# A change to a kernel

A Trainium2 kernel in Tile. Each change is traced through the code before it is run; then its result is given, and at the end why.

## The inputs

From the reference program:

~~~python
D_MODEL = 1024
BATCH = 1
SEQ = 1024
DEPTH = 2
DEC_BATCH = 1
DEC_SEQ = 2048
PAST_LEN = 128
N_EVEN = (DEPTH + 1) // 2
N_ODD = DEPTH // 2
EPS = 1e-6
F32 = jnp.float32
S5_WIDTH = D_MODEL // 2
S5_GROUP = 16
S5_GROUPS = S5_WIDTH // S5_GROUP
S5_STATE = 64
DT_MIN = 1e-3
DT_MAX = 1e-1
RW_WIDTH = D_MODEL // 2
RW_HEAD = 64
RW_HEADS = RW_WIDTH // RW_HEAD
RW_LORA_W = 64
RW_LORA_A = 64
RW_LN_EPS = 64e-5
RW_SHIFTED = 3 * RW_WIDTH + RW_LORA_W + RW_LORA_A
EVEN_IN = 2 * S5_WIDTH + RW_SHIFTED + RW_WIDTH
EVEN_MIX = S5_WIDTH + RW_WIDTH
AT_HEADS = 16
AT_KV_HEADS = 4
AT_GROUP = AT_HEADS // AT_KV_HEADS
AT_HEAD_DIM = D_MODEL // AT_HEADS
AT_WINDOW = 128
AT_BLOCK = 128
AT_WIDTH = AT_HEADS * AT_HEAD_DIM
AT_KV_WIDTH = AT_KV_HEADS * AT_HEAD_DIM
ODD_IN = 2 * AT_WIDTH + 2 * AT_KV_WIDTH
NEG_INF = -1e30
kernel_name = "hybrid_s5_rwkv7_swa_encoder"
~~~

The reference program's inputs, by name, type and shape:

~~~text
x_prompt: float32 [1, 1024, 1024]
x_sample: float32 [1, 2048, 1024]
ev_norm: float32 [1, 1024]
ev_w_in: float32 [1, 1024, 3200]
s5_a_re: float32 [1, 2, 32, 64]
s5_a_im: float32 [1, 2, 32, 64]
s5_log_dt: float32 [1, 2, 32]
s5_b_re: float32 [1, 2, 32, 64, 16]
s5_b_im: float32 [1, 2, 32, 64, 16]
s5_c_re: float32 [1, 2, 32, 16, 64]
s5_c_im: float32 [1, 2, 32, 16, 64]
s5_d: float32 [1, 512]
s5_glu_w: float32 [1, 512, 512]
s5_glu_b: float32 [1, 512]
rw_mu: float32 [1, 1664]
rw_w0: float32 [1, 2, 512]
rw_w_up: float32 [1, 2, 64, 512]
rw_a0: float32 [1, 512]
rw_a_up: float32 [1, 64, 512]
rw_k_k: float32 [1, 512]
rw_k_a: float32 [1, 512]
rw_r_k: float32 [1, 8, 64]
rw_ln_g: float32 [1, 512]
rw_ln_b: float32 [1, 512]
ev_w_out: float32 [1, 1024, 1024]
od_norm: float32 [1, 1024]
od_w_in: float32 [1, 1024, 2560]
at_q_norm: float32 [1, 64]
at_k_norm: float32 [1, 64]
at_sink: float32 [1, 16]
od_w_out: float32 [1, 1024, 1024]
~~~

## The kernel

This version passes the check below. Parts that the changes do not touch are left out, as marked.

~~~python
import itertools
import math
from bisect import insort
from collections import deque
from contextlib import ExitStack, contextmanager
import concourse.bass as bass
import concourse.tile as tile
from concourse import mybir
from concourse.masks import make_identity
F32 = mybir.dt.float32
F32R = mybir.dt.float32r
I32 = mybir.dt.int32
AF = mybir.ActivationFunctionType
ALU = mybir.AluOpType
PSUM = bass.MemoryType.PSUM
DRAM = bass.MemoryType.DRAM
MULT, ADD, SUB, MAX, MIN = ALU.mult, ALU.add, ALU.subtract, ALU.max, ALU.min
P = 128
# ... lines 19 to 30 left out
        self.need, self.at = need, t
# ... lines 32 to 36 left out
        self.at = max(self.at, t)
# ... lines 38 to 60 left out
class Plan:
# ... lines 62 to 80 left out
    def run(self):
        while self.tasks:
            best = {}
            for task in sorted(self.tasks, key=lambda x: x[0]):
# ... lines 85 to 91 left out
                if eng == "PE":
                    cost, cols = cost
# ... lines 94 to 122 left out
class Arena:
# ... lines 124 to 143 left out
    def find(free, size, grain):
# ... lines 145 to 160 left out
        (*_, r, a), lo, b = best
# ... lines 162 to 169 left out
    def tile(self, shape, dtype, name):
        if name not in self.made:
            self.made[name] = self.pool.tile(shape, dtype, name=name)
        return self.made[name]
class Asked:
    def __init__(self, root):
        self.root, self.list = root, []
    def take(self, size):
        self.list.append(size)
        return 0, 0, size
class Buffers:
    def __init__(self, arenas, bufs):
        self.arenas, self.bufs, self.rings = arenas, bufs, {}
    def tile(self, shape, dtype, name, bufs=None):
        ring = self.rings.setdefault(name, [0])
        n = bufs or self.bufs
        at = ring[0] % n
        ring[0] += 1
        size = math.prod(shape[1:])
        arena = self.arenas.get(dtype, self.arenas[F32])
        if size <= 64 and dtype != F32R:
            arena = self.arenas.get("small", arena)
        if len(ring) <= at + 1:
            ring.append((arena, *arena.take(size)))
        _, r, lo, hi = ring[at + 1]
        assert lo + size <= hi, name
        t = arena.root[r][:shape[0], lo:lo + size]
        if t.dtype != dtype:
            t = t.bitcast(dtype)
        if len(shape) == 2:
            return t
        dims = [f"d{i}" for i in range(1, len(shape))]
        return t.rearrange(f"p ({' '.join(dims)}) -> p {' '.join(dims)}", **dict(zip(dims, shape[1:])))
class Program:
# ... lines 204 to 207 left out
    def __init__(self, kern, st, groups):
        self.tc = tc = kern.tc
        nc = tc.nc
        self.ops, self.group, self.rank, self.seen, self.sums, self.pools = [], 0, 0, {}, {}, []
        self.tensor, self.scalar, self.vector = Engine(self, "PE", nc.tensor), Engine(self, "ACT", nc.scalar), Engine(self, "DVE", nc.vector)
# ... lines 213 to 216 left out
        with tc.tile_pool(name="dry", bufs=1) as pool, tc.tile_pool(name="dryp", bufs=1, space=PSUM) as psum:
            roots = [pool.tile([P, 16384], F32, name="dry")], [psum.tile([P, 512], F32, name="dry")]
            for _, *phases in groups:
# ... lines 220 to 222 left out
                asked.append([x.list for x in (*self.sbuf.values(), self.psum[F32])])
# ... lines 224 to 227 left out
        self.sbuf = {x: Arena([pool.tile([P, n or 1], F32R if x == F32R else F32, name=f"sb{i}")], 1, n) for i, (x, n) in enumerate(zip(self.sbuf, need))}
        pool = st.enter_context(tc.tile_pool(name="ps", bufs=1, space=PSUM))
# ... lines 230 to 235 left out
    def run(self, phases):
        self.pools = []
        with ExitStack() as st:
            for self.rank, phase in enumerate(phases):
                phase(st)
    @contextmanager
    def tile_pool(self, name, bufs=1, space=None):
        pool = Buffers(self.psum if space == PSUM else self.sbuf, bufs)
        self.pools.append(pool)
        yield pool
    def record(self, phases, slack):
# ... lines 247 to 251 left out
        at = [0.0] * len(n)
        for i in range(first, len(self.ops)):
            o = self.ops[i]
            r = o[3]
            at[r] += (0.99 / n[r]) if len(n) > 1 else 0.0
            self.ops[i] = o[:3] + (self.group + at[r], o[4], slack)
        for pool in self.pools:
            for ring in pool.rings.values():
                for arena, r, lo, hi in ring[1:]:
                    used = self.seen.get(arena.root[r].tensor.name, [])
                    arena.give(r, lo, hi, max((self.ops[i][3] + i * 1e-7 for q, _, i in used if q[2] < hi and lo < q[3]), default=-1.0))
# ... lines 263 to 276 left out
    @staticmethod
    def cost(eng, op, out, ins, a, k):
        n = max(math.prod(x.shape[1:]) for x in [out] + ins)
        if eng == "PE":
            if op == "transpose":
                return 0.055 if ins[0].dtype == F32R else 0.107
            m, n = (math.prod(x.shape[1:]) for x in ins[:2])
            return n / 2400 if ins[0].dtype == F32R else max(n / 600, m / 600 if n > 32 else m / 1200)
        column = sum(x.shape != out.shape and math.prod(x.shape[1:]) == 1 for x in ins)
# ... lines 286 to 291 stand in the diff
            if ALU.pow in a or ALU.pow in k.values():
                return 0.29 + 0.165 * n
            return 0.035 + n / 1200 if op in ("memset", "iota", "affine_select") else 0.147 + n * 0.0021
        return math.prod(out.shape) * 4 / 360e3
    def note(self, eng, op, fn, a, k):
        if self.dry:
            return
        isap = lambda x: hasattr(x, "tensor") and hasattr(x, "ap")
        outs = [k[n] for n in ("out", "accum_out") if isap(k.get(n))]
        rest = list(a)
        if "out" not in k:
            outs.insert(0, rest.pop(0))
        ins = [x for x in rest if isap(x)] + [x for n, x in k.items() if n not in ("out", "accum_out") and isap(x)]
        me = len(self.ops)
        deps = set()
        for x, write in [(x, False) for x in ins] + [(x, True) for x in outs]:
# ... lines 308 to 312 left out
            for o in old:
                q, w, at = o
                if (w or write) and at != me and q[0] < r[1] and r[0] < q[1] and q[2] < r[3] and r[2] < q[3]:
                    deps.add(at)
                    if write and r[0] <= q[0] and q[1] <= r[1] and r[2] <= q[2] and q[3] <= r[3]:
                        continue
                keep.append(o)
            keep.append((r, write, me))
# ... lines 321 to 326 left out
        self.ops.append((eng, self.cost(eng, op, outs[-1] if outs[-1] is not k.get("accum_out") else outs[0], ins, a, k), deps, self.rank, lambda: fn(*a, **k)))
    def put(self):
        ops = self.ops
        after = [[] for _ in ops]
        left = [0] * len(ops)
        early = [0.0] * len(ops)
        for i, (_, _, deps, *_) in enumerate(ops):
            left[i] = len(deps)
            for d in deps:
                after[d].append(i)
        clock = dict.fromkeys(("PE", "ACT", "DVE", "POOL", "SP"), 0.0)
        ready = {e: [] for e in clock}
        for i, o in enumerate(ops):
# ... lines 340 to 380 left out
class Kern:
# ... lines 382 to 395 left out
    NTW, ZL, RL = 1, 0.3, 3
    NTT, NRK = 1, 2
# ... lines 398 to 401 left out
    def __init__(self, tc, ins, outs, seg=512):
        self.tc, self.nc, self.ins, self.seg = tc, tc.nc, ins, seg
        self.seqs = [(ins["x_prompt"][0], outs[0][0]), (ins["x_sample"][0], outs[1][0])]
        self.L = [x.shape[0] for x, _ in self.seqs]
    def consts(self, cp):
        nc = self.nc
        self.ident = cp.tile([P, P], F32, name="ident")
        make_identity(nc, self.ident)
# ... lines 410 to 423 left out
    def dense_pools(self, st, hbufs, wbufs):
        tc = self.tc
        self.xp = st.enter_context(tc.tile_pool(name="xp", bufs=4))
        self.sm = st.enter_context(tc.tile_pool(name="sm", bufs=6))
        self.hp = st.enter_context(tc.tile_pool(name="hp", bufs=hbufs))
        self.wp = st.enter_context(tc.tile_pool(name="wp", bufs=wbufs))
        self.pst = st.enter_context(tc.tile_pool(name="pst", bufs=2, space=PSUM))
        self.psm = st.enter_context(tc.tile_pool(name="psm", bufs=4, space=PSUM))
    def norm_rows(self, xt, out):
# ... lines 433 to 436 left out
        rs = self.sm.tile([P, 1], F32, name="rs")
        nc.gpsimd.tensor_tensor(rs, ss, self.mhalf[:, 0:1], ALU.pow)
        nc.vector.tensor_scalar(out, xt, rs[:, 0:1], None, MULT)
    def normed_T(self, x_dram, t0, T, gain, keep=None):
        nc = self.nc
        groups = []
        for g0 in range(0, T, 512):
# ... lines 444 to 454 left out
            for k in range(KT):
                pt = self.pst.tile([P, 512], F32, name="pt")
# ... lines 457 to 473 left out
    def weight(self, w_cols, scale=1.0):
# ... lines 475 to 478 left out
        at = 0
# ... lines 480 to 484 left out
        nc.scalar.activation(hi, raw, AF.Copy, scale=scale)
# ... lines 486 to 496 left out
        ps = self.psm.tile([P, 512], F32, name="acc")
# ... lines 498 to 502 left out
    def spill_tiles(self, dp):
        self.sp = []
        for s, L in enumerate(self.L):
# ... lines 506 to 512 left out
            t["ys"] = [dp.tile([8, 16, 8, L // 8], F32, name=f"ys{s}_{p}") for p in range(4)]
# ... lines 514 to 538 left out
    def input_u(self, st):
        nc, tc = self.nc, self.tc
        W = self.ins["ev_w_in"][0]
        cp = st.enter_context(tc.tile_pool(name="iuc", bufs=1))
# ... lines 543 to 546 left out
        for s, L in enumerate(self.L):
            t = self.sp[s]
            for t0 in range(0, L, 1024):
                T = min(1024, L - t0)
                us = [op.tile([P, 8, min(1024, max(self.L)) // 8], F32, name=f"u{p}")[:, :, :T // 8] for p in range(4)]
# ... lines 552 to 576 left out
    def input_rkv(self, st):
        nc, ins, tc = self.nc, self.ins, self.tc
        W = ins["ev_w_in"][0]
        cp = st.enter_context(tc.tile_pool(name="p1c", bufs=1))
        col = lambda n, v: self.column(cp, v, n)
# ... lines 582 to 598 left out
        self.sm = st.enter_context(tc.tile_pool(name="sm", bufs=4))
        self.hp = st.enter_context(tc.tile_pool(name="hp", bufs=1))
        self.wp = st.enter_context(tc.tile_pool(name="wp", bufs=2))
# ... lines 602 to 605 left out
        psx = st.enter_context(tc.tile_pool(name="psx", bufs=2, space=PSUM))
        SEGW = min(max(self.L), self.seg) + (P if max(self.L) > self.seg else 0)
        for s, L in enumerate(self.L):
            t = self.sp[s]
            for t0 in range(0, L, self.seg):
                T = min(self.seg, L - t0)
# ... lines 612 to 619 left out
                def shifted(cb, bi, out):
# ... lines 621 to 634 left out
                    lr = op.tile([P, SEGW], F32, name="lr")
# ... lines 636 to 644 left out
                for p in range(4):
# ... lines 646 to 649 left out
                        pa = psx.tile([P, 512], F32, name="px")
# ... lines 651 to 655 left out
                    pss = psx.tile([P, 512], F32, name="px")
# ... lines 657 to 662 left out
                    rb = op.tile([P, SEGW], F32, name="lr")[:, :w]
                    nc.vector.tensor_copy(rb.rearrange("t (m c) -> t m c", c=64), ri.unsqueeze(2).broadcast_to([P, 2 * nt, 64]))
                    for c, n in chunks:
                        pr = psx.tile([P, 512], F32, name="px")
# ... lines 667 to 684 left out
                        pv = psx.tile([P, 512], F32, name="px")
# ... lines 686 to 688 left out
                        pn = psx.tile([P, 512], F32, name="px")
# ... lines 690 to 694 left out
    def gates(self, plan, st):
        nc, tc = self.nc, self.tc
        wp = st.enter_context(tc.tile_pool(name="gw", bufs=1))
        hp = st.enter_context(tc.tile_pool(name="gh", bufs=self.GH))
        zp = st.enter_context(tc.tile_pool(name="gz", bufs=2))
        pp = st.enter_context(tc.tile_pool(name="gp", bufs=2, space=PSUM))
        tiles = [(name, s, i) for name in ("zr", "zs") for s, L in enumerate(self.L) for i in range(L // P)]
        half = len(tiles) // 2
# ... lines 703 to 708 left out
        def weight(name, b, *waits):
            t = yield "SP", (1, 1.46), *waits
            W = self.ins["ev_w_zr"] if name == "zr" else self.ins["ev_w_in"][0][:, ZS0:ZS0 + 512]
            nc.sync.dma_start(w[:, :, P * b:P * b + P], W[:, P * b:P * b + P].rearrange("(k p) c -> p k c", p=P))
            ready[name, b].mark(t)
        def activation(n):
            name, s, i = tiles[n]
            t = yield "SP", (1, 1.46), hr
            h = hp.tile([P, KT, P], F32, name="h")
            nc.sync.dma_start(h, self.sp[s]["h"][i // 4][i % 4])
            acts[n] = h, hr.take()
            loaded[n].mark(t)
# ... lines 721 to 728 left out
        def store(name, s, i, ps, t, free):
            for m2 in (0, 2):
                t1 = yield "ACT", 0.27, t, zr
# ... lines 732 to 735 left out
                t1 = yield "DVE", 0.34, t1
# ... lines 737 to 739 left out
                t1 = yield "SP", (1, 0.37), t1 + self.ZL
# ... lines 741 to 799 left out
        def unit(n, s, t0, m2, ps, t, free):
            for e in range(2):
                m = m2 + e
                t1 = yield "ACT", 0.36, t, zr
# ... lines 804 to 808 left out
                t1 = yield "DVE", 0.34, t1
# ... lines 810 to 813 left out
                t1 = yield "SP", (1, 0.37), t1 + self.ZL
# ... lines 815 to 836 left out
        nc, ins = self.nc, self.ins
# ... lines 838 to 872 left out
    def rwkv(self, plan, st):
        tc, nc = self.tc, self.nc
        cp = st.enter_context(tc.tile_pool(name="p2c", bufs=1))
# ... lines 876 to 879 left out
        ip = st.enter_context(tc.tile_pool(name="ip", bufs=1))
# ... lines 881 to 883 left out
        py = st.enter_context(tc.tile_pool(name="py", bufs=2, space=PSUM))
        C = math.exp(-0.5) / 2
# ... lines 886 to 926 left out
        def decays():
            for h in every:
# ... lines 929 to 955 left out
                t1 = t
# ... lines 957 to 1066 left out
        def inverted():
            for win in windows:
# ... lines 1069 to 1083 left out
                for d in range(2):
                    t = yield "DVE", 0.4 if d == 0 else 0.6, t, ring_tt[d]
                    tt = ip.tile([P, 16, 32], F32, name=f"tt{d}", bufs=self.NTT)
# ... lines 1087 to 1113 left out
        def chain(hs):
            state = again = 0.0
            for h in hs:
# ... lines 1117 to 1119 left out
                for ci in range(4):
                    c2, c4 = ci // 2, nat(ci)
                    c1 = c4 % 2
# ... lines 1123 to 1135 left out
                    for j in range(2):
                        sys = h["sys"] - 16 * d + c2 * 4 + c1 * 2 + j
                        for q in range(4):
                            rows = slice(32 * q, 32 * q + 32)
                            nc.tensor.matmul(pu[rows, 2 + j, :], win["tt"][d][0][rows, sys, :], u1[rows, j, :], start=True, stop=True, tile_position=(32 * q, 32 * q))
                    win["tt"][d][1].mark(t)
                    t = yield "ACT", 0.64, t
                    for q in range(4):
                        rows = slice(32 * q, 32 * q + 32)
                        nc.scalar.copy(rt[rows, c1, 2 * q:2 * q + 2, :], pu[rows, 2:4])
                    plan.add(1, outputs(h, ci, c4, t, (ltfree, rtfree) if ci % 2 else ()))
                    nh = h if ci < 3 else h["next"]
                    if nh:
# ... lines 1149 to 1151 left out
                        for p in range(4):
                            nc.tensor.matmul(pu[0:64, 4 + p, :], lt[:, c1, 4 + p, 64:P], rt[:, c1, 4 + p, :], start=True, stop=True)
                            nc.tensor.matmul(pu[64:P, 4 + p, :], lt[:, c1, p, 64:P], rt[:, c1, p, :], start=True, stop=True)
# ... lines 1155 to 1157 left out
                        for o in range(2):
                            rows = slice(64 * o, 64 * o + 64)
                            nc.vector.tensor_tensor(nrt[rows, n4 % 2, 4 - 4 * o:8 - 4 * o, :], pu[rows, 4:8], nh["wc"][rows, :, n4:n4 + 1].broadcast_to([64, 4, 64]), MULT)
# ... lines 1161 to 1164 left out
        def outputs(h, ci, c4, t, frees):
            s, d, ti = h["s"], h["d"], h["ti"]
            c1, c2 = c4 % 2, ci // 2
# ... lines 1168 to 1170 left out
            pY = py.tile([P, 2, 64], F32, name="pY")
            for j in range(2):
                for q in range(4):
                    u = 2 * q + j
                    nc.tensor.matmul(pY[32 * q:32 * q + 32, j, :], lt[:, c1, u, 32:64], rt[:, c1, u, :], start=True, stop=True)
# ... lines 1176 to 1178 left out
            if ci == 0:
                h["y"] = ep.tile([P, 4, P], F32, name=f"ys{d}", bufs=1)
                h["y free"] = ring_ys[d].take()
            nc.scalar.copy(h["y"][:, c4, :], pY.rearrange("r j v -> r (j v)"))
            yfree.mark(t)
            if ci == 3:
                t = yield "SP", (4, 0.73), t + 2.0
                dst = self.sp[s]["y"][d][ti].rearrange("(n i) c -> i n c", i=32)
# ... lines 1187 to 1214 left out
    def accurate_exp(self, pool, x, name):
        nc = self.nc
        V = nc.vector
# ... lines 1218 to 1222 left out
        V.tensor_scalar(k, k, MAGIC, None, SUB)
        V.tensor_scalar(k, k, -126.0, 127.0, MAX, MIN)
        V.scalar_tensor_tensor(out=x, in0=k, scalar=-0.693145751953125, in1=x, op0=MULT, op1=ADD)
        V.scalar_tensor_tensor(out=x, in0=k, scalar=-1.4286068203094172e-06, in1=x, op0=MULT, op1=ADD)
# ... lines 1227 to 1237 left out
    def reduce_angle(self, pool, x, name):
        V = self.nc.vector
        k = pool.tile(list(x.shape), F32, name=f"{name}k")
        V.tensor_scalar(k, x, 1.0 / (2 * math.pi), MAGIC, MULT, ADD)
        V.tensor_scalar(k, k, MAGIC, None, SUB)
        for c in TWO_PI:
            V.scalar_tensor_tensor(out=x, in0=k, scalar=-c, in1=x, op0=MULT, op1=ADD)
        V.tensor_scalar(x, x, math.pi, -math.pi, MIN, MAX)
    def sincos(self, pool, x, name):
# ... lines 1247 to 1249 left out
        nc.scalar.activation(sn, x, AF.Sin)
        nc.vector.tensor_scalar(cs, x, -1.0, None, MULT)
        nc.vector.tensor_tensor(x, x, cs, MIN)
        nc.vector.tensor_scalar(x, x, math.pi / 2, None, ADD)
        nc.scalar.activation(cs, x, AF.Sin)
        return sn, cs
    def cmul(self, outr, outi, ar, ai, br, bi, t):
        V = self.nc.vector
        V.tensor_tensor(outr, ar, br, MULT)
        V.tensor_tensor(t, ai, bi, MULT)
        V.tensor_tensor(outr, outr, t, SUB)
        V.tensor_tensor(outi, ar, bi, MULT)
        V.tensor_tensor(t, ai, br, MULT)
        V.tensor_tensor(outi, outi, t, ADD)
    def s5_consts(self, st):
# ... lines 1265 to 1271 stand in the diff
        ar, ai, dt = sm("ar"), sm("ai"), sm("dt")
        nc.sync.dma_start(ar, ins["s5t_a_re"])
        nc.sync.dma_start(ai, ins["s5t_a_im"])
        for d in range(2):
            nc.sync.dma_start(dt[64 * d:64 * d + 64], ins["s5_log_dt"][0, d:d + 1].broadcast_to([64, G]))
        dt = self.accurate_exp(tp, dt, "e1")
        x, th = sm("x"), sm("th")
        V.tensor_tensor(x, ar, dt, MULT)
        V.tensor_tensor(th, ai, dt, MULT)
# ... lines 1281 to 1305 stand in the diff
        V.tensor_tensor(den, den, t2, ADD)
        V.reciprocal(den, den)
        nr, qr, qi = sm("nr"), sm("qr"), sm("qi")
        V.tensor_scalar(nr, lr, 1.0, None, SUB)
        V.tensor_tensor(qr, nr, ar, MULT)
        V.tensor_tensor(t2, li, ai, MULT)
        V.tensor_tensor(qr, qr, t2, ADD)
        V.tensor_tensor(qr, qr, den, MULT)
        V.tensor_tensor(qi, li, ar, MULT)
        V.tensor_tensor(t2, nr, ai, MULT)
        V.tensor_tensor(qi, qi, t2, SUB)
        V.tensor_tensor(qi, qi, den, MULT)
        b = [tp.tile([P, G, 16], F32, name=f"b{i}") for i in range(2)]
        self.bb = [cp.tile([P, G, 16], F32, name=f"bb{i}") for i in range(2)]
        self.cc = [cp.tile([P, G, 16], F32, name=f"cc{i}") for i in range(2)]
        for i, n in enumerate(("re", "im")):
            nc.sync.dma_start(b[i], ins[f"s5t_b_{n}"])
            nc.sync.dma_start(self.cc[i], ins[f"s5t_c_{n}"])
# ... lines 1324 to 1339 stand in the diff
        self.reduce_angle(tp, ph16, "ph")
# ... lines 1341 to 1347 stand in the diff
            V.tensor_tensor(lo, ph, hi, SUB)
            shp = [P, G, m]
            n_ = cnt[:, 0:m].unsqueeze(1).broadcast_to(shp)
            ang = tp.tile(shp, F32, name="ang")
            al = tp.tile(shp, F32, name="al")
            kk = tp.tile(shp, F32, name="kk")
            V.tensor_tensor(ang, n_, hi.unsqueeze(2).broadcast_to(shp), MULT)
            V.tensor_tensor(al, n_, lo.unsqueeze(2).broadcast_to(shp), MULT)
            V.tensor_scalar(kk, ang, 1.0 / (2 * math.pi), MAGIC, MULT, ADD)
            V.tensor_scalar(kk, kk, MAGIC, None, SUB)
            f = lambda a: a.rearrange("q g m -> q (g m)")
            V.scalar_tensor_tensor(out=f(ang), in0=f(kk), scalar=-TWO_PI[0], in1=f(ang), op0=MULT, op1=ADD)
            V.tensor_tensor(ang, ang, al, ADD)
# ... lines 1361 to 1414 stand in the diff
            cr, ci = (x[:, gs, :].unsqueeze(2).broadcast_to(shp) for x in self.cc)
            fl = lambda a: a.rearrange("q g t c -> q (g t c)")
            V.tensor_tensor(cw[0], pr, cr, MULT)
            V.tensor_tensor(t0, pi, ci, MULT)
            V.tensor_tensor(fl(cw[0]), fl(cw[0]), fl(t0), SUB)
# ... lines 1420 to 1508 stand in the diff
        for k, r in enumerate(rows):
            c = r.shape[-1]
            raw = tmp.tile([P, raw_tile[1]], F32, name=raw_tile[0][k % len(raw_tile[0])], bufs=raw_tile[2])[:, :c]
            nc.sync.dma_start(raw, r)
            hi = pool.tile([P, c], F32R, name=f"{name}h{k}")
            lo = pool.tile([P, c], F32R, name=f"{name}l{k}")
            nc.scalar.activation(hi, raw, AF.Copy, scale=scale)
            nc.vector.scalar_tensor_tensor(out=lo, in0=raw, scalar=scale, in1=f32(hi), op0=MULT, op1=SUB)
            his.append(hi)
            los.append(lo)
# ... lines 1519 to 1521 left out
    def project_rows(self, psp, lhs, w, cols, ps=None):
        nc = self.nc
        if ps is None:
            ps = psp.tile([P, 512], F32, name="acc")[:, :cols.stop - cols.start]
        kt = len(lhs)
        for k in range(kt):
            (ah, al), wh, wl = lhs[k], w[0][k][:, cols], w[1][k][:, cols]
# ... lines 1529 to 1532 left out
    def even_out(self, st):
        tc, nc, ins = self.tc, self.nc, self.ins
        cp = st.enter_context(tc.tile_pool(name="eoc", bufs=1))
# ... lines 1536 to 1544 left out
        yp = st.enter_context(tc.tile_pool(name="eoy", bufs=self.YF))
        sm = st.enter_context(tc.tile_pool(name="eos", bufs=4))
        psm = st.enter_context(tc.tile_pool(name="psm", bufs=4, space=PSUM))
        pst = st.enter_context(tc.tile_pool(name="pst", bufs=2, space=PSUM))
        for s, L in enumerate(self.L):
            t = self.sp[s]
            sizes = [self.T1] * (512 // self.T1) if s == 0 else []
            sizes += [512] * (L // 512 - (s == 0))
            for t0, TT in zip(itertools.accumulate([0] + sizes), sizes):
                mh = [mp.tile([P, 512], F32R, name=f"mh{k}")[:, :TT] for k in range(8)]
                ml = [mp.tile([P, 512], F32R, name=f"ml{k}")[:, :TT] for k in range(8)]
                zs, zr = (lp.tile([P, 4, 4, P], F32, name="z")[:, :TT // P] for _ in range(2))
                mix = [lp.tile([P, 4, 256], F32, name="mix") for _ in range(TT // 256)]
# ... lines 1558 to 1562 left out
                def emit(k, m):
                    nc.scalar.activation(mh[k], m, AF.Copy)
                    nc.vector.tensor_tensor(ml[k], m, f32(mh[k]), SUB)
# ... lines 1566 to 1575 left out
                for i in range(TT // P):
                    ti = t0 // P + i
                    yf = yp.tile([P, 8, 64], F32, name="yf")
                    yr = lp.tile([P, 8, 64], F32, name="yr", bufs=self.YR)
                    fl = lambda a: a.rearrange("t u v -> t (u v)")
                    nc.sync.dma_start(fl(yf), t["y"][0][ti])
                    nc.sync.dma_start(fl(yr), t["y"][1][ti])
                    nc.gpsimd.tensor_tensor(yf, yf, yr, ADD)
                    mean = sm.tile([P, 8], F32, name="mean")
                    nc.vector.tensor_reduce(mean, yf, mybir.AxisListType.X, ADD)
                    nc.vector.tensor_scalar(mean, mean, 1.0 / 64, None, MULT)
                    nc.gpsimd.tensor_tensor(yf, yf, mean.unsqueeze(2).broadcast_to([P, 8, 64]), SUB)
                    yq = lp.tile([P, 512], F32, name="bo").rearrange("t (u v) -> t u v", v=64)
                    nc.scalar.activation(yq, yf, AF.Square)
                    var = sm.tile([P, 8], F32, name="var")
# ... lines 1591 to 1593 left out
                    nc.vector.tensor_tensor(yf, yf, var.unsqueeze(2).broadcast_to([P, 8, 64]), MULT)
                    yn.append(fl(yf))
                for b in range(4):
                    pt = pst.tile([P, 512], F32, name="pt")[:, :TT]
                    for i, y in enumerate(yn):
                        nc.tensor.transpose(pt[:, i * P:(i + 1) * P], y[:, b * P:(b + 1) * P], self.ident)
                    bo = lp.tile([P, 512], F32, name="bo")[:, :TT]
                    nc.sync.dma_start(bo, t["bon"][2 * (b % 2):2 * (b % 2) + 2, 1 - b // 2, :, t0:t0 + TT])
                    nc.vector.scalar_tensor_tensor(out=bo, in0=pt, scalar=lng[:, b:b + 1], in1=bo, op0=MULT, op1=ADD)
# ... lines 1603 to 1607 left out
                for i in range(TT // P):
# ... lines 1609 to 1611 left out
                    for c in range(2):
                        cs = slice(512 * c, 512 * c + 512)
# ... lines 1614 to 1616 left out
    def odd_in(self, st):
        nc, ins, tc = self.nc, self.ins, self.tc
        W = ins["od_w_in"][0]
        cp = st.enter_context(tc.tile_pool(name="oic", bufs=1))
# ... lines 1621 to 1623 left out
        nc.sync.dma_start(gqk, ins["at_q_norm"][0:1].broadcast_to([P, 64]))
        nc.sync.dma_start(gk, ins["at_k_norm"][0:1].broadcast_to([P, 64]))
# ... lines 1626 to 1631 left out
        for s, L in enumerate(self.L):
            t = self.sp[s]
            for t0 in range(0, L, self.seg):
                T = min(self.seg, L - t0)
# ... lines 1636 to 1677 left out
    def attention(self, st):
        nc, ins, tc = self.nc, self.ins, self.tc
        V, Q = nc.vector, nc.gpsimd
        cp = st.enter_context(tc.tile_pool(name="atc", bufs=1))
        sink = cp.tile([P, 16], F32, name="sink")
        nc.sync.dma_start(sink, ins["at_sink"][0:1].broadcast_to([P, 16]))
        ident = cp.tile([P, P], F32R, name="ident")
# ... lines 1685 to 1687 left out
        hp = st.enter_context(tc.tile_pool(name="ath", bufs=16))
        sm = st.enter_context(tc.tile_pool(name="ats", bufs=6))
        pss = st.enter_context(tc.tile_pool(name="pss", bufs=self.B1, space=PSUM))
        pst = st.enter_context(tc.tile_pool(name="pst", bufs=self.B2, space=PSUM))
# ... lines 1692 to 1705 left out
        def keys(j):
# ... lines 1707 to 1719 left out
            for x, dst in ((0, khh), (1, kll)):
                pt = pst.tile([P, 512], F32R, name="pt")
# ... lines 1722 to 1726 left out
        def queries(j):
            s, i = blocks[j]
            qt = []
            for half in range(2):
# ... lines 1731 to 1736 left out
                for h4 in range(2):
                    pt = pst.tile([P, 512], F32R, name="pt")
# ... lines 1739 to 1744 left out
        Q.iota(rel, pattern=[[-1, 384]], base=128, channel_multiplier=1, allow_small_or_imprecise_dtypes=True)
# ... lines 1746 to 1750 left out
        def scores(j, kv, qts):
# ... lines 1752 to 1758 left out
            den, m, nm, es = (sm.tile([P, 4], F32, name=x) for x in ("den", "m", "nm", "es"))
# ... lines 1760 to 1762 left out
                ps = pss.tile([P, 384], F32, name="ps")
# ... lines 1764 to 1783 left out
        def values(j, kv, ss, first, nk):
            s, i = blocks[j]
            half, e = divmod(kv, 2)
# ... lines 1787 to 1794 left out
            for b in range(nk):
                pt = pst.tile([P, 512], F32, name="pt")
                for g in range(4):
                    nc.tensor.transpose(pt[:, g * P:(g + 1) * P], ss[g][:, b * P:(b + 1) * P], self.ident)
                ph = hp.tile([P, 512], F32R, name="ph", bufs=3)
# ... lines 1800 to 1861 left out
    def build(self):
        tc = self.tc
        with ExitStack() as root:
            cp = root.enter_context(tc.tile_pool(name="cp", bufs=1))
            dp = root.enter_context(tc.tile_pool(name="dp", bufs=1, space=DRAM))
            self.consts(cp)
            self.spill_tiles(dp)
            with tc.tile_pool(name="s5c", bufs=1) as pool:
# ... lines 1870 to 1893 left out
def kernel(**inputs):
# ... lines 1895 to 1898 left out
    ins = {n: nc.dram_tensor("in_" + n, a.shape, mybir.dt.from_np(a.dtype), kind="ExternalInput").ap() for n, a in arrays.items()}
# ... lines 1900 to 1904 left out
~~~

## The check

Each version is built for the chip and then run in the instruction-level simulator with its race detector on. The run must end, and the outputs must be finite and agree with the reference within bounds. A version can fail by a data race, a semaphore race, a deadlock, NaN or inf, wrong values, a read of memory that it has not written, or a refusal by the build. The simulator fills memory that was never written with NaN and refuses most reads of bytes that still belong to an earlier tile. Tile gives a tile its slot at its first write; tiles of one tag take their slots in the order in which the code first writes them, while other ready work may be reordered; a deadlock over slots is found when the kernel is built.

## Change 1, to the kernel above

~~~diff
--- before.py
+++ after.py
@@ -286,6 +286,8 @@
         if eng == "ACT":
             return 0.051 + n / 1200 + 0.043 * (ins[0].space != PSUM) + 0.093 * (column + ("accum_out" in k))
         if eng == "DVE":
+            if op == "tensor_tensor_scan":
+                return 0.067 + n / 455
             fast = op in ("tensor_copy", "tensor_scalar", "memset") and all(x.space != PSUM for x in [out] + ins)
             return 0.067 + n / (1920 if fast else 960) + 0.062 * (column > 0 or "accum_out" in k)
         if eng == "POOL":
@@ -1265,7 +1267,7 @@
         nc, ins = self.nc, self.ins
         cp = self.kept
         tp = st.enter_context(self.tc.tile_pool(name="s5t", bufs=1))
-        self.NA = (max(self.L) // 8 + 2 + 15) // 16
+        self.NA = (max(self.L) // 16 + 2 + 15) // 16
         V = nc.vector
         G = 32
         sm = lambda n, w=G: tp.tile([P, w], F32, name=n)
@@ -1281,25 +1283,24 @@
         mag = self.accurate_exp(tp, x, "e2")
         self.reduce_angle(tp, th, "th")
         phi = sm("phi")
-        V.tensor_scalar(phi, th, 8.0, None, MULT)
+        V.tensor_scalar(phi, th, 16.0, None, MULT)
         self.reduce_angle(tp, phi, "ph")
         sn, cs = self.sincos(tp, th, "th")
-        lr, li = sm("lr"), sm("li")
+        pt = [tp.tile([P, 18, G], F32, name=f"pt{i}") for i in range(2)]
+        tt = tp.tile([P, 8, G], F32, name="ptmp")
+        V.memset(pt[0][:, 0], 1.0)
+        V.memset(pt[1][:, 0], 0.0)
+        lr, li = (x[:, 1] for x in pt)
         V.tensor_tensor(lr, mag, cs, MULT)
         V.tensor_tensor(li, mag, sn, MULT)
-        pw = [cp.tile([P, G, 10], F32, name=f"pw{i}") for i in range(2)]
-        cur = [sm("pr0"), sm("pi0")]
-        V.memset(cur[0], 1.0)
-        V.memset(cur[1], 0.0)
-        tt = sm("ptmp")
-        for tau in range(10):
-            for i in range(2):
-                V.tensor_copy(pw[i][0:64, :, tau], cur[i][0:64])
-                V.tensor_copy(pw[i][64:P, :, 9 - tau], cur[i][64:P])
-            if tau < 9:
-                new = [sm(f"pr{tau % 2 + 1}"), sm(f"pi{tau % 2 + 1}")]
-                self.cmul(new[0], new[1], cur[0], cur[1], lr, li, tt)
-                cur = new
+        for n, m in ((1, 1), (2, 2), (4, 4), (8, 8), (16, 1)):
+            at, to = slice(1, 1 + m), slice(1 + n, 1 + n + m)
+            by = [x[:, n:n + 1].broadcast_to([P, m, G]) for x in pt]
+            self.cmul(pt[0][:, to], pt[1][:, to], pt[0][:, at], pt[1][:, at], *by, tt[:, :m])
+        pw = [cp.tile([P, G, 18], F32, name=f"pw{i}") for i in range(2)]
+        for i in range(2):
+            V.tensor_copy(pw[i][0:64].rearrange("q g t -> q t g"), pt[i][0:64])
+            V.tensor_copy(pw[i][64:P, :, ::-1].rearrange("q g t -> q t g"), pt[i][64:P])
         den, t2 = sm("den"), sm("t2")
         V.tensor_tensor(den, ar, ar, MULT)
         V.tensor_tensor(t2, ai, ai, MULT)
@@ -1324,16 +1325,11 @@
         t3 = tp.tile([P, G, 16], F32, name="t3")
         bc = lambda a: a.unsqueeze(2).broadcast_to([P, G, 16])
         self.cmul(self.bb[0], self.bb[1], bc(qr), bc(qi), b[0], b[1], t3)
-        self.bd = [[cp.tile([P, G, 16], F32, name=f"bd{d}{i}") for i in range(2)] for d in range(2)]
-        for d in range(2):
-            for i in range(2):
-                nc.gpsimd.memset(self.bd[d][i], 0.0)
-                V.tensor_copy(self.bd[d][i][64 * d:64 * d + 64], self.bb[i][64 * d:64 * d + 64])
         self.pw = pw
-        self.mag8 = cp.tile([P, G], F32, name="mag8")
-        V.tensor_tensor(self.mag8, mag, mag, MULT)
-        V.tensor_tensor(self.mag8, self.mag8, self.mag8, MULT)
-        V.tensor_tensor(self.mag8, self.mag8, self.mag8, MULT)
+        self.mag16 = cp.tile([P, G], F32, name="mag16")
+        V.tensor_tensor(self.mag16, mag, mag, MULT)
+        for _ in range(3):
+            V.tensor_tensor(self.mag16, self.mag16, self.mag16, MULT)
         V.tensor_scalar(phi[64:P], phi[64:P], -1.0, None, MULT)
         ph16 = sm("ph16")
         V.tensor_scalar(ph16, phi, 16.0, None, MULT)
@@ -1341,7 +1337,7 @@
         cnt = tp.tile([P, 32], F32, name="cnt")
         nc.gpsimd.iota(cnt, pattern=[[1, 32]], base=0, channel_multiplier=0, allow_small_or_imprecise_dtypes=True)
         self.rot = []
-        for nm, ph, m in (("ra", ph16, self.NA), ("rb", phi, 16)):
+        for nm, ph, m in (("rb", phi, 16), ("ra", ph16, self.NA)):
             hi = sm(nm + "h")
             lo = sm(nm + "l")
             V.tensor_scalar(hi, ph, 3.0 * 2 ** 11, 3.0 * 2 ** 11, ADD, SUB)
@@ -1361,54 +1357,52 @@
             for c in TWO_PI[1:]:
                 V.scalar_tensor_tensor(out=f(ang), in0=f(kk), scalar=-c, in1=f(ang), op0=MULT, op1=ADD)
             V.tensor_scalar(ang, ang, math.pi, -math.pi, MIN, MAX)
-            s_ = cp.tile(shp, F32, name=nm + "s")
-            c_ = cp.tile(shp, F32, name=nm + "c")
-            nc.scalar.activation(s_, ang, AF.Sin)
+            cs_ = cp.tile([P, G, 2, m], F32, name=nm)
+            nc.scalar.activation(cs_[:, :, 1], ang, AF.Sin)
             V.tensor_scalar(al, ang, -1.0, None, MULT)
             V.tensor_tensor(ang, ang, al, MIN)
             V.tensor_scalar(ang, ang, math.pi / 2, None, ADD)
-            nc.scalar.activation(c_, ang, AF.Sin)
-            self.rot.append((c_, s_))
-        self.ip = [cp.tile([P, G, 8], F32, name=f"ip{i}") for i in range(2)]
-        pr = [tp.tile([P, G, 8], F32, name=f"ipr{i}") for i in range(2)]
+            nc.scalar.activation(cs_[:, :, 0], ang, AF.Sin)
+            self.rot.insert(0, cs_)
+        self.ip = [cp.tile([P, G, 16], F32, name=f"ip{i}") for i in range(2)]
+        pr = [tp.tile([P, G, 16], F32, name=f"ipr{i}") for i in range(2)]
         for i in range(2):
-            V.tensor_copy(pr[i][0:64], pw[i][0:64, :, 7::-1])
-            V.tensor_copy(pr[i][64:P], pw[i][64:P, :, 9:1:-1])
-        t8 = tp.tile([P, G, 8], F32, name="t8")
+            V.tensor_copy(pr[i][0:64], pw[i][0:64, :, 15::-1])
+            V.tensor_copy(pr[i][64:P], pw[i][64:P, :, 17:1:-1])
         e = [sm("er"), sm("ei")]
-        V.tensor_copy(e[0], self.rot[1][0][:, :, 1])
-        V.tensor_scalar(e[1][0:64], self.rot[1][1][0:64, :, 1], -1.0, None, MULT)
-        V.tensor_copy(e[1][64:P], self.rot[1][1][64:P, :, 1])
-        b8 = lambda a: a.unsqueeze(2).broadcast_to([P, G, 8])
-        self.cmul(self.ip[0], self.ip[1], b8(e[0]), b8(e[1]), pr[0], pr[1], t8)
-        dv = tp.tile([16, G], F32, name="dv")
-        nc.sync.dma_start(dv, ins["s5t_d"])
-        self.dd = cp.tile([16, G, 16], F32, name="dd")
-        V.tensor_tensor(self.dd, self.ident[0:16, 0:16].unsqueeze(1).broadcast_to([16, G, 16]), dv.unsqueeze(2).broadcast_to([16, G, 16]), MULT)
+        V.tensor_copy(e[0], self.rot[1][:, :, 0, 1])
+        V.tensor_scalar(e[1][0:64], self.rot[1][0:64, :, 1, 1], -1.0, None, MULT)
+        V.tensor_copy(e[1][64:P], self.rot[1][64:P, :, 1, 1])
+        self.cmul(self.ip[0], self.ip[1], bc(e[0]), bc(e[1]), pr[0], pr[1], t3)
+        self.dv = cp.tile([16, G], F32, name="dv")
+        nc.sync.dma_start(self.dv, ins["s5t_d"])
     def s5(self, st):
         tc, nc = self.tc, self.nc
         V, Q = nc.vector, nc.gpsimd
-        nb = [L // 8 for L in self.L]
+        nb = [L // 16 for L in self.L]
         col = [1, nb[0] + 3]
         W = nb[0] + nb[1] + 4
         assert nb[0] <= nb[1]
         W0, WT = nb[0] + 2, nb[0] + 2 + 16 * self.NA
         cp = st.enter_context(tc.tile_pool(name="s5l", bufs=1))
         wp = st.enter_context(tc.tile_pool(name="s5w", bufs=1))
-        gp = st.enter_context(tc.tile_pool(name="s5g", bufs=1))
+        gp = st.enter_context(tc.tile_pool(name="s5g", bufs=2))
         ps = st.enter_context(tc.tile_pool(name="s5p", bufs=1, space=PSUM))
         live = cp.tile([P, 2, W], F32, name="live")
         Q.memset(live, 1.0)
         for c in (0, nb[0] + 1, nb[0] + 2, W - 1):
             Q.memset(live[:, :, c:c + 1], 0.0)
-        us = [cp.tile([P, W], F32, name=f"u{i}") for i in range(2)]
-        gt = cp.tile([P, 2 * W + 2], F32, name="gt")
-        for x in (*us, gt):
+        us = [cp.tile([P, 2 * W], F32, name=f"u{i}") for i in range(2)]
+        gts = [cp.tile([P, 2 * W + 2], F32, name=f"gt{i}") for i in range(2)]
+        for x in (*us, *gts):
             Q.memset(x, 0.0)
         NG = 4
+        bd = cp.tile([P, 2, 2, NG, 16], F32, name="bd")
+        Q.memset(bd[0:64, 1], 0.0)
+        Q.memset(bd[64:P, 0], 0.0)
         for p in range(8):
             gs = slice(NG * p, NG * p + NG)
-            shp = [P, NG, 10, 16]
+            shp = [P, NG, 18, 16]
             cw = [wp.tile(shp, F32, name=f"cw{i}") for i in range(2)]
             t0 = wp.tile(shp, F32, name="t0")
             pr, pi = (x[:, gs, :].unsqueeze(3).broadcast_to(shp) for x in self.pw)
@@ -1420,89 +1414,84 @@
             V.tensor_tensor(cw[1], pr, ci, MULT)
             V.tensor_tensor(t0, pi, cr, MULT)
             V.scalar_tensor_tensor(out=fl(cw[1]), in0=fl(cw[1]), scalar=-1.0, in1=fl(t0), op0=MULT, op1=SUB)
-            shp = [P, NG, 8, 16]
+            shp = [P, NG, 16, 16]
             wr = [wp.tile(shp, F32, name=f"wi{i}") for i in range(2)]
-            t1 = wp.tile(shp, F32, name="t1")
+            t1 = t0[:, :, 0:16]
             ir, ii = (x[:, gs, :].unsqueeze(3).broadcast_to(shp) for x in self.ip)
             br, bi = (x[:, gs, :].unsqueeze(2).broadcast_to(shp) for x in self.bb)
             self.cmul(wr[0], wr[1], ir, ii, br, bi, t1)
-            strip = wp.tile([16, NG, 15, 16], F32, name="strip")
-            iw = wp.tile([P, NG, 2, P], F32, name="iw")
+            strip = wp.tile([16, NG, 31, 16], F32, name="strip")
+            iw = wp.tile([P, NG, 2, 2, P], F32, name="iw")
+            for d in range(2):
+                for i in range(2):
+                    nc.scalar.copy(bd[64 * d:64 * d + 64, d, i], self.bb[i][64 * d:64 * d + 64, gs])
+            for g in range(NG):
+                pk = ps.tile([P, 512], F32, name="pk")
+                c0, c1 = (cw[i][:, g].rearrange("q t c -> q (t c)") for i in range(2))
+                for o, d, cols in ((slice(0, 256), 1, slice(32, 288)), (slice(240, 256), 0, slice(0, 16)), (slice(256, 496), 0, slice(16, 256))):
+                    for i, c in enumerate((c0, c1)):
+                        nc.tensor.matmul(pk[0:16, o], bd[:, d, i, g], c[:, cols], start=i == 0 and o.start != 240, stop=i == 1 and o.start != 0)
+                nc.scalar.copy(strip[:, g].rearrange("q t c -> q (t c)"), pk[0:16, 0:496])
+            for g in range(NG):
+                pt = ps.tile([P, 512], F32, name="pk")
+                for i in range(2):
+                    for h in range(2):
+                        nc.tensor.transpose(pt[:, (2 * i + h) * P:(2 * i + h + 1) * P], wr[i][:, g, 8 * h:8 * h + 8].rearrange("q j c -> q (j c)"), self.ident)
+                nc.scalar.copy(iw[:, g].rearrange("q i h c -> q (i h c)"), pt)
+            dd = wp.tile([16, NG, 16], F32, name="dd")
+            V.tensor_tensor(dd, self.ident[0:16, 0:16].unsqueeze(1).broadcast_to([16, NG, 16]), self.dv[:, gs].unsqueeze(2).broadcast_to([16, NG, 16]), MULT)
+            V.tensor_tensor(strip[:, :, 15, :], strip[:, :, 15, :], dd, ADD)
+            k0 = wp.tile([P, 2, NG, 2 * P], F32, name="k0")
+            for j in range(16):
+                nc.sync.dma_start(k0[16 * (j % 8):16 * (j % 8) + 16, j // 8], strip[:, :, 15 - j:31 - j, :].rearrange("c g t m -> c g (t m)"))
             for g in range(NG):
                 gg = NG * p + g
-                pk = ps.tile([P, 512], F32, name="pk")
-                c0, c1 = (cw[i][:, g].rearrange("q t c -> q (t c)") for i in range(2))
-                bd = [[self.bd[d][i][:, gg, :] for i in range(2)] for d in range(2)]
-                nc.tensor.matmul(pk[0:16, 0:128], bd[1][0], c0[:, 32:160], start=True, stop=False)
-                nc.tensor.matmul(pk[0:16, 0:128], bd[1][1], c1[:, 32:160], start=False, stop=False)
-                nc.tensor.matmul(pk[0:16, 112:128], bd[0][0], c0[:, 0:16], start=False, stop=False)
-                nc.tensor.matmul(pk[0:16, 112:128], bd[0][1], c1[:, 0:16], start=False, stop=True)
-                nc.tensor.matmul(pk[0:16, 128:240], bd[0][0], c0[:, 16:128], start=True, stop=False)
-                nc.tensor.matmul(pk[0:16, 128:240], bd[0][1], c1[:, 16:128], start=False, stop=True)
-                nc.scalar.copy(strip[:, g].rearrange("q t c -> q (t c)"), pk[0:16, 0:240])
-            for g in range(0, NG, 2):
-                pt = ps.tile([P, 512], F32, name="pk")
+                u, gt = us[gg % 2], gts[gg % 2]
+                for s in range(2):
+                    nc.sync.dma_start(u[:, 2 * col[s]:2 * (col[s] + nb[s])], self.sp[s]["u"][gg // 8][gg % 8].rearrange("c j n -> j c n"))
+                uh = [u.rearrange("q (n h) -> q h n", h=2)[:, h] for h in range(2)]
+                m = [P, 2, self.NA, 16]
+                acs, asc = (self.rot[0][:, gg, x].unsqueeze(3).broadcast_to(m) for x in (slice(0, 2), slice(None, None, -1)))
+                bc_, bs = (self.rot[1][:, gg, i].unsqueeze(1).unsqueeze(1).broadcast_to(m) for i in range(2))
+                ph = gp.tile([P, 3, WT], F32, name="ph")
+                rot = ph[:, 1:3, W0:].rearrange("q i (a b) -> q i a b", b=16)
+                r1 = gp.tile(m, F32, name="r1", bufs=1)
+                Q.tensor_tensor(r1, asc, bs, MULT)
+                V.tensor_tensor(rot, acs, bc_, MULT)
+                V.tensor_tensor(rot[:, 0], rot[:, 0], r1[:, 0], SUB)
+                V.tensor_tensor(rot[:, 1], rot[:, 1], r1[:, 1], ADD)
+                nc.scalar.copy(ph[:, 1:3, 0:W0], ph[:, 1:3, W0:2 * W0])
+                nc.scalar.activation(ph[:, 0, 0:W], ph[:, 2, 0:W], AF.Copy, scale=-1.0)
+                px = ps.tile([P, 512], F32, name="px", bufs=2)[:, :2 * W].rearrange("q (i w) -> q i w", i=2)
+                for i in range(2):
+                    for h in range(2):
+                        nc.tensor.matmul(px[:, i], iw[:, g, i, h], uh[h], start=h == 0, stop=h == 1)
+                x = gp.tile([P, 2, W], F32, name="x")
+                y = gp.tile([P, 2, W], F32, name="y", bufs=1)
+                V.tensor_tensor(x, px, ph[:, 1:2, 0:W].broadcast_to([P, 2, W]), MULT)
+                V.tensor_tensor(y, px, ph[:, 0::2, 0:W], MULT)
+                Q.tensor_tensor(x, x, y[:, ::-1], ADD)
+                xf = x.rearrange("q i w -> q (i w)")
+                m16 = gp.tile([P, 2 * W], F32, name="m16", bufs=1)
+                nc.scalar.activation(m16, live.rearrange("q i w -> q (i w)"), AF.Copy, scale=self.mag16[:, gg:gg + 1])
+                V.tensor_tensor_scan(gt[0:64, 2:2 * W + 2], m16[0:64], xf[0:64], 0.0, MULT, ADD)
+                V.tensor_tensor_scan(gt[64:P, 0:2 * W][:, ::-1], m16[64:P, ::-1], xf[64:P, ::-1], 0.0, MULT, ADD)
+                gr, gi = (a.unsqueeze(1).broadcast_to([P, 2, W]) for a in (gt[:, 1:W + 1], gt[:, W + 1:2 * W + 1]))
+                h = gp.tile([P, 2, W], F32, name="h")
+                h2 = gp.tile([P, 2, W], F32, name="h2", bufs=1)
+                V.tensor_tensor(h, gr, ph[:, 1:3, 0:W], MULT)
+                Q.tensor_tensor(h2, gi, ph[:, 0:2, 0:W], MULT)
+                V.tensor_tensor(h, h, h2, ADD)
+                py = ps.tile([P, 512], F32, name="py")[:, :2 * W].rearrange("q (h w) -> q h w", h=2)
                 for e in range(2):
                     for i in range(2):
-                        nc.tensor.transpose(pt[:, (2 * e + i) * P:(2 * e + i + 1) * P], wr[i][:, g + e].rearrange("q j c -> q (j c)"), self.ident)
-                nc.scalar.copy(iw[:, g:g + 2].rearrange("q g i c -> q (g i c)"), pt)
-            V.tensor_tensor(strip[:, :, 7, :], strip[:, :, 7, :], self.dd[:, gs], ADD)
-            k0 = wp.tile([P, NG, P], F32, name="k0")
-            for j in range(8):
-                nc.sync.dma_start(k0[16 * j:16 * j + 16].rearrange("c g m -> c g m"), strip[:, :, 7 - j:15 - j, :].rearrange("c g t m -> c g (t m)"))
-            for g in range(NG):
-                gg = NG * p + g
-                u = us[gg % 2]
+                        nc.tensor.matmul(py[:, e], k0[:, i, g, P * e:P * e + P], uh[i], start=i == 0, stop=False)
+                    for i in range(2):
+                        nc.tensor.matmul(py[:, e], cw[i][:, g, 1 + 8 * e:9 + 8 * e, :].rearrange("q t c -> q (t c)"), h[:, i], start=False, stop=i == 1)
+                yo = gp.tile([P, 2 * W], F32, name="yo", bufs=1)
+                nc.scalar.copy(yo.rearrange("q (w h) -> q h w", h=2), py)
                 for s in range(2):
-                    nc.sync.dma_start(u[:, col[s]:col[s] + nb[s]], self.sp[s]["u"][gg // 8][gg % 8].rearrange("c j n -> j c n"))
-                m = [P, self.NA, 16]
-                (ac, as_), (bc_, bs) = self.rot
-                ac, as_ = (x[:, gg, :].unsqueeze(2).broadcast_to(m) for x in (ac, as_))
-                bc_, bs = (x[:, gg, :].unsqueeze(1).broadcast_to(m) for x in (bc_, bs))
-                ph = gp.tile([P, 3, WT], F32, name="ph", bufs=2)
-                rc, rs = (ph[:, i, W0:].rearrange("q (a b) -> q a b", b=16) for i in (1, 2))
-                r1 = gp.tile(m, F32, name="r1")
-                r2 = gp.tile(m, F32, name="r2")
-                Q.tensor_tensor(r1, as_, bs, MULT)
-                V.tensor_tensor(rc, ac, bc_, MULT)
-                Q.tensor_tensor(r2, ac, bs, MULT)
-                V.tensor_tensor(rs, as_, bc_, MULT)
-                V.tensor_tensor(rc, rc, r1, SUB)
-                V.tensor_tensor(rs, rs, r2, ADD)
-                nc.scalar.copy(ph[:, 1:3, 0:W0], ph[:, 1:3, W0:2 * W0])
-                nc.scalar.activation(ph[:, 0, 0:W], ph[:, 2, 0:W], AF.Copy, scale=-1.0)
-                NS, C, S = (ph[:, i, 0:W] for i in range(3))
-                px = [ps.tile([P, 512], F32, name=f"px{i}") for i in range(2)]
-                for i in range(2):
-                    nc.tensor.matmul(px[i][:, :W], iw[:, g, i, :], u, start=True, stop=True)
-                xr, xi = px[0][:, :W], px[1][:, :W]
-                x = gp.tile([P, 2, W], F32, name="x")
-                y = gp.tile([P, 2, W], F32, name="y")
-                V.tensor_tensor(x[:, 0], xr, C, MULT)
-                V.tensor_tensor(y[:, 1], xr, NS, MULT)
-                V.tensor_tensor(x[:, 1], xi, C, MULT)
-                V.tensor_tensor(y[:, 0], xi, S, MULT)
-                xf, yf = (a.rearrange("q i w -> q (i w)") for a in (x, y))
-                Q.tensor_tensor(xf, xf, yf, ADD)
-                m8 = gp.tile([P, 2 * W], F32, name="m8")
-                nc.scalar.activation(m8, live.rearrange("q i w -> q (i w)"), AF.Copy, scale=self.mag8[:, gg:gg + 1])
-                V.tensor_tensor_scan(gt[0:64, 2:2 * W + 2], m8[0:64], xf[0:64], 0.0, MULT, ADD)
-                V.tensor_tensor_scan(gt[64:P, 0:2 * W][:, ::-1], m8[64:P, ::-1], xf[64:P, ::-1], 0.0, MULT, ADD)
-                gr, gi = (a.unsqueeze(1).broadcast_to([P, 2, W]) for a in (gt[:, 1:W + 1], gt[:, W + 1:2 * W + 1]))
-                h = gp.tile([P, 2, W], F32, name="h")
-                h2 = gp.tile([P, 2, W], F32, name="h2")
-                V.tensor_tensor(h, gr, ph[:, 1:3, 0:W], MULT)
-                Q.tensor_tensor(h2, gi, ph[:, 0:2, 0:W], MULT)
-                hf, h2f = (a.rearrange("q i w -> q (i w)") for a in (h, h2))
-                Q.tensor_tensor(hf, hf, h2f, ADD)
-                py = ps.tile([P, 512], F32, name="py")
-                nc.tensor.matmul(py[:, :W], k0[:, g, :], u, start=True, stop=False)
-                nc.tensor.matmul(py[:, :W], cw[0][:, g, 1:9, :].rearrange("q t c -> q (t c)"), h[:, 0], start=False, stop=False)
-                nc.tensor.matmul(py[:, :W], cw[1][:, g, 1:9, :].rearrange("q t c -> q (t c)"), h[:, 1], start=False, stop=True)
-                yo = gp.tile([P, W], F32, name="yo")
-                nc.scalar.copy(yo, py[:, :W])
-                for s in range(2):
-                    nc.sync.dma_start(self.sp[s]["ys"][gg // 8][gg % 8].rearrange("c j n -> j c n"), yo[:, col[s]:col[s] + nb[s]])
+                    nc.sync.dma_start(self.sp[s]["ys"][gg // 8][gg % 8].rearrange("c j n -> j c n"), yo[:, 2 * col[s]:2 * (col[s] + nb[s])])
     def load_rows(self, pool, tmp, rows, name, scale, raw_tile):
         nc = self.nc
         his, los = [], []
~~~

### Trace

1. The hunks in order.
- `cost`: a DVE price for `tensor_tensor_scan`; emission order only.
- `NA` is formed from `L // 16`.
- `phi` becomes 16·th; powers 0..17 are built by doubling in `pt` [P,18,G]; `pw` grows to 18.
- `self.bd` is removed; `mag16` replaces `mag8`.
- The rotation loop runs `rb` first; cos and sin share `cs_`; `insert(0, ...)`; `ip` grows to 16; `dv` is kept, `dd` moves into `s5`.
- `s5`: blocks of 16 tokens; `us`, `gts`, `bd`, `strip`, `iw`, `k0`, `px`, `py`, `yo` take new shapes; `t1` aliases `t0`; `gp` gets 2 buffers.

2. Sizes. L = 1024, 2048 give nb = 64, 128; col = 1, 67; W = 196; NA = 145 // 16 = 9; W0 = 66; WT = 66 + 144 = 210. 2W = 392 ≤ 512 fits one bank. The copy `ph[:, 1:3, W0:2 * W0]` reads columns 66..131, and `0:W` ends at 195, both inside 210.

3. Powers. (n,m) = (1,1) writes slot 2 from 1·1; (2,2) writes 3,4 from {1,2}·λ²; (4,4) writes 5..8; (8,8) writes 9..16; (16,1) writes 17. Outputs `1+n..n+m` never overlap inputs `1..m` or `n`. All 18 slots are written before `pw` copies them: forward rows hold λ^t, backward rows λ^(17−t). `pr` gives forward λ^(15−j) and, from `17:1:-1`, backward λ^j; the old pattern was λ^(7−j) and λ^j.

4. Does the loop order break a buffer? `ang`, `al`, `kk` are rings of one slot by name, and `Buffers.tile` asserts `lo + size <= hi`. With NA = 9 < 16 the larger request must come first: `rb` takes 512, `ra` needs 288. The swap satisfies the assert, and `insert(0, cs_)` leaves `rot[0]` = ra, `rot[1]` = rb. `cs_[:, :, 0]` is cos and `[:, :, 1]` sin, which `e` reads at index 1. `t3` [P,G,16] matches the new `cmul`.

5. Rotation. `acs` = (cos a, sin a), `asc` = (sin a, cos a). `rot` = (ac·bc, as·bc), `r1` = (as·bs, ac·bs); SUB gives the cosine of the sum, ADD the sine. `x` = (xr·C, xi·C); `ph[:, 0::2]` = (NS, S) gives `y` = (xr·NS, xi·S); `y[:, ::-1]` adds xi·S to the first and xr·NS to the second, equal to the removed lines. The DVE multiplies take one PSUM input each; both GpSimd additions and products have SBUF operands only.

6. PSUM bits in `pk`. The Trainium skill, "PSUM — Partial Sum Buffer", states that a starting matmul clears the written-bits of the whole bank on its quadrants, not the data, and that later matmuls add where set and overwrite where clear. Columns 0:256 start at i = 0 and add at i = 1; 240:256 has no start and adds twice, closing with `stop`; 256:496 starts afresh after the first group is complete, and 0:256 keeps its data. The copy reads 0:496, all written. Backward columns 32:288 are t = 2..17, powers 15..0, at strip 0..15; forward t = 0..15 lands at strip 15..30. The centre is 15, where `dd` is added.

7. `px` and `py` hold two groups per bank. `px[:, 0]` finishes h = 0,1 before `px[:, 1]` starts; `py[:, 0]` finishes its four matmuls before e = 1 starts. The Trainium skill, "TensorE: Matmul & The Clock Gate", states that matmuls start and end in program order, but `put` may reorder emission. Could the start of `px[:, 1]` be emitted between the two matmuls of `px[:, 0]`? The printed overlap test in `note` sees disjoint columns 0:196 and 196:392, so it alone adds no edge. Lines 308 to 312 and 321 to 326, which form the region and presumably use `self.sums`, are left out. Both matmuls of a `px` group need the same `iw` copy and the same `u`, so they become ready together. In `py`, the e = 1 start needs only `k0` and `u`, while the last two matmuls of e = 0 need `h`; with byte-only edges it would be hoisted into the open group and erase the `k0` term. The printed lines leave this open.

8. Token layout. The spill has shape [8,16,8,L/8] as given for `ys`; partition (j,c), column n8 holds token 8·n8 + j. The load writes columns 2..129 and 134..389, widths 128 and 256 = L/8. `uh[h]` at column n is block 2n + h; since 2·col is even, h is the half of the 16-token block. Columns 0,1,130..133,390,391 stay zero from `Q.memset`. `yo` interleaves by the same `(w h)`, and the stores read the same ranges.

9. `k0`. For j = 0, rows 0:16, half 0, strip 15:31; j = 7, rows 112:128, strip 8:24; j = 8, rows 0:16, half 1, strip 7:23; j = 15, rows 112:128, half 1, strip 0:16. Output token t meets strip index 15 − j + t. Columns `P * e` select tokens 8e..8e+7, and half i pairs with `uh[i]`. All of `k0` is written. `iw[:, g, i, h]` comes from slot 2i + h of `pt`, matching `(i h c)`. `cw` slices 1:9 and 9:17 give forward λ^(t+1), backward λ^(16−t).

10. Who writes `bd`? The memsets cover [0:64, 1] and [64:P, 0]; the copies cover [0:64, 0] and [64:P, 1] on every p. Together all of it, and the rewrite overlaps the earlier matmul reads, so `note` orders it. Each copy reads and writes the same partitions.

11. `t1 = t0[:, :, 0:16]` is strided over g; `cmul` applies no rearrange to it, and `t0` is last read by the DVE `scalar_tensor_tensor` before. `gts`: forward scan writes 2..393, backward 0..391; reads 1..392 meet the zeroed column 1 (rows 0:64) and 392 (rows 64:128), each buffer memset once. `live` zeroes columns 0, 65, 66, 195.

12. Space. PSUM was pk, px0, px1, py and is pk, px twice, py: four banks. SBUF words in `wp` go from about 5950 to 3456 + 2048 + 1984 + 2048 + 2048 + 64 = 11648. `gp` goes from 2418 + 288·2·... corrected: ph 2436, r1 and r2 800, six tiles of 776, yo 388 = 8280, to 1260 + 288 + 784 + 784 + four of 392 = 4684. `cp` goes from 2330 to 392 + 784 + 788 + 256 = 2220. Net about +2000 words; kept tiles net −512 +512 +512 −512 −2048 plus small. Arena totals are left out, and growth is small.

13. Weighing. Indices, signs, first writes and operand rules close. The riskiest new access is the e = 1 start in the shared `py` bank, closed inside each group by `start=i == 0` and across groups only if emission keeps the groups whole, which rests on unprinted lines; `pk` and the `pu` banks rely on the same handling. No printed line shows a fault, so the forecast is a pass, with wrong values the first alternative.

Verdict before the run: it passes the check (chance of passing: 70 in 100).

### Result

The version passed the check. It also gave the right result on a Trainium2 chip.

## Why change 1 passed

A near version failed with a data race:

~~~text
PsumBankConflict: PSUM bank conflict (core 0): PE WRITE(ps4_1728) and the earlier PE WRITE(ps4_1728) both use PSUM bank 4, partitions 0-31, and nothing orders them: the earlier instruction is PE instruction #772 and engine PE is only synchronized with PE instructions through #768. PSUM collision: two Tensor Engine matmuls from different row tiles (stationary operands at SBUF partitions 64 and 0, tiling mode 64x32) write the same PSUM bank quadrant (partitions 0-15 and 0-15) without ordering. The PE array runs different row tiles of one tiling mode concurrently; on trn2 this is NRT error 1004 (PSUM_COLLISION) at 4 or more fp32 columns per matmul and silently wrong sums at 1-2 columns.
[cut]
~~~

From that version to this one (the hunks that bear on the fault; 2 others are left out):

~~~diff
--- before.py
+++ after.py
@@ -1402,4 +1398,7 @@
             Q.memset(x, 0.0)
         NG = 4
+        bd = cp.tile([P, 2, 2, NG, 16], F32, name="bd")
+        Q.memset(bd[0:64, 1], 0.0)
+        Q.memset(bd[64:P, 0], 0.0)
         for p in range(8):
             gs = slice(NG * p, NG * p + NG)
@@ -1424,12 +1423,13 @@
             strip = wp.tile([16, NG, 31, 16], F32, name="strip")
             iw = wp.tile([P, NG, 2, 2, P], F32, name="iw")
+            for d in range(2):
+                for i in range(2):
+                    nc.scalar.copy(bd[64 * d:64 * d + 64, d, i], self.bb[i][64 * d:64 * d + 64, gs])
             for g in range(NG):
-                gg = NG * p + g
                 pk = ps.tile([P, 512], F32, name="pk")
                 c0, c1 = (cw[i][:, g].rearrange("q t c -> q (t c)") for i in range(2))
-                half = lambda d, x: x[64 * d:64 * d + 64]
                 for o, d, cols in ((slice(0, 256), 1, slice(32, 288)), (slice(240, 256), 0, slice(0, 16)), (slice(256, 496), 0, slice(16, 256))):
                     for i, c in enumerate((c0, c1)):
-                        nc.tensor.matmul(pk[0:16, o], half(d, self.bb[i][:, gg, :]), half(d, c[:, cols]), start=i == 0 and o.start != 240, stop=i == 1 and o.start != 0)
+                        nc.tensor.matmul(pk[0:16, o], bd[:, d, i, g], c[:, cols], start=i == 0 and o.start != 240, stop=i == 1 and o.start != 0)
                 nc.scalar.copy(strip[:, g].rearrange("q t c -> q (t c)"), pk[0:16, 0:496])
             for g in range(NG):
~~~

The most fragile place is the accumulation into `pk[0:16, o]`, where the backward terms (d = 1) and the forward terms (d = 0) write one PSUM bank and share columns 240:256. The near version passed `half(d, self.bb[i][:, gg, :])` and `half(d, c[:, cols])`, 64-row operands starting at SBUF partition 64 for d = 1 and 0 for d = 0. The message names this: stationary operands at partitions 64 and 0, tiling mode 64x32, both writing partitions 0-15 of bank 4 without ordering. Instruction #772 and the later write, which the message does not number, are likely two of these matmuls. The deciding rule stands in the message and agrees with the Trainium skill, "PSUM — Partial Sum Buffer": different row tiles may not write one bank at the same time, software must order them, and on trn2 the result is error 1004 or wrong sums.

This version uses `bd[:, d, i, g]` and `c[:, cols]`, both spanning all 128 partitions from partition 0, so all six matmuls of a trip use all 128 rows of the array and no second row tile exists. `Q.memset(bd[0:64, 1], 0.0)` and `Q.memset(bd[64:P, 0], 0.0)` zero the unwanted direction, and the copies fill the other halves, so the sums are the intended ones. The kernel before the change was protected the same way by the zero-padded `self.bd`.

The trace in hindsight. The forecast held, but the trace did not name the row-tile rule that the full-height `bd` satisfies; steps 6 and 10 checked flags, columns, first writes and the order of the rewrite, but not the start partitions of the stationary operands. Step 12 is false: "six tiles of 776, yo 388 = 8280". The old W was 128 + 256 + 4 = 388, the old NA 17 and the old WT 130 + 272 = 402; ph 2412, r1 and r2 544, five of 776 (x, y, m8, h, h2) and yo 388 give 7224. The net over `wp`, `gp` and `cp` is then about +3050 words, not the "about +2000" of the trace. The closing remark on `pu` has no ground in the printed lines, whose `pu` matmuls all carry `start=True, stop=True` and so leave no group open. Step 7 rested on left-out lines. The right values in the simulator and on the chip settle that doubt: the emitted order kept the `px` and `py` sums right. The space doubt is settled by the build.

To carry over. When several matmuls write one PSUM bank and quadrant, check the start partition and height of each stationary operand. Operands sliced at partitions 0 and 64 are different row tiles and, where they run in one tiling mode and write the same bank quadrant, need ordering; a zero-padded 128-row operand avoids the pair.
